# A change to a kernel

A Trainium2 kernel in raw Bass. Each change is traced through the code before it is run; then its result is given, and at the end why.

## The inputs

From the reference program:

~~~python
D_MODEL = 1024
BATCH = 1
SEQ = 256
DEPTH = 1
CTX_LEN = 256
GRID_W = 64
A_HEADS = 4
A_DK = 128
A_DV = 128
A_KW = A_HEADS * A_DK
A_VW = A_HEADS * A_DV
A_CHUNK = 64
B_GROUPS = 4
B_GW = 128
B_W = B_GROUPS * B_GW
B_CHUNK = 2 * GRID_W
D_FF = -(-8 * D_MODEL // (3 * 256)) * 256
N_MOD = 6
EPS = 1e-6
CTX_STATE_COLS = 2 * A_KW + A_VW
SPLIT_IDX = (A_KW, 2 * A_KW, 2 * A_KW + A_VW, 3 * A_KW + A_VW, 3 * A_KW + 2 * A_VW,
             3 * A_KW + 2 * A_VW + B_W, 3 * A_KW + 2 * A_VW + 2 * B_W,
             3 * A_KW + 2 * A_VW + 2 * B_W + D_MODEL)
IN_COLS = 3 * A_KW + 2 * A_VW + 2 * B_W + 2 * D_MODEL
DEPTH_2 = 2
N_MIXERS = 2
N_SB_LAYERS = (DEPTH_2 + 1) // 2
N_MLA_LAYERS = DEPTH_2 // 2
Q_BLOCK = 128
SB_HEADS = 16
SB_HEAD_DIM = D_MODEL // SB_HEADS
MLA_HEADS = 16
MLA_Q_LORA = 256
MLA_KV_LORA = 128
MLA_NOPE_DIM = 64
MLA_ROPE_DIM = 32
MLA_V_DIM = 64
ROPE_THETA = 10000.0
D_FF_2 = 2816
FFN_RESIDUAL_WEIGHT = 0.5
N_NORMS_PER_LAYER = 6
def setup_inputs(seed=0):
    out = dict(first_inputs(seed))
    for name, value in second_inputs(seed + 1).items():
        if name != "x":
            out[name + "_2"] = value
    return out
def setup_inputs(seed=0):
    import zlib
    import numpy as np
    out = dict(_drawn_inputs(seed))
    spreads = {}
    factors = {'ctx': 4.762,
     'c_ctx': 6.229,
     'b_mod': 3.159,
     'g_norm_a': 2.827,
     'ln_v_g': 5.714,
     'ln_v_b': 36.357,
     'b_s': 3.184,
     'mla_q_norm_2': 3.235}
    for name, (base, spread) in spreads.items():
        noise = np.random.default_rng([zlib.crc32(name.encode()), seed]).standard_normal(out[name].shape)
        drawn = base * np.exp(spread * noise) if base else spread * noise
        out[name] = __import__('jax').numpy.asarray(drawn.astype(out[name].dtype))
    for name, factor in factors.items():
        out[name] = (out[name] * factor).astype(out[name].dtype)
    return out
~~~

## The kernel

This version passes the check below. Parts that the changes do not touch are left out, as marked.

~~~python
from contextlib import ExitStack
import concourse.bass as bass
from concourse import mybir
F32 = mybir.dt.float32
F32R = mybir.dt.float32r
I32 = mybir.dt.int32
ALU = mybir.AluOpType
ACT = mybir.ActivationFunctionType
AX = mybir.AxisListType.X
P = 128
T = 256
D = 1024
KD = D // P
# ... lines 14 to 19 left out
C_ID, C_ONE, C_TRI, C_NEG, C_INV, C_SGN, C_SEL, C_END = 0, 128, 256, 384, 640, 641, 642, 644
S_CC, S_BMOD, S_GMIX, S_GFFN, S_GFIN, S_GNA, S_LBG, S_NG2, S_QN, S_KVN, S_END = (
    0, 16, 64, 72, 80, 88, 89, 105, 201, 203, 204)
class Lane:
    def __init__(self, eng, sem):
        self.eng, self.sem, self.n, self.met = eng, sem, 0, {}
    def wait(self, *marks):
        for m in marks:
            if not m:
                continue
            if isinstance(m, list):
                self.wait(*m)
                continue
            sem, value = m
            if self.met.get(id(sem), 0) < value:
                self.met[id(sem)] = value
                self.eng.wait_ge(sem, value)
    def do(self, fn, *marks):
        self.wait(*marks)
        self.n += 1
        fn(self.eng).then_inc(self.sem, 1)
        return self.mark
    def quiet(self, fn, *marks):
        self.wait(*marks)
        fn(self.eng)
    @property
    def mark(self):
        return (self.sem, self.n)
class Slot:
    def __init__(self, t):
        self.t, self.busy = t, []
class Turn:
    def __init__(self, slots):
        self.slots, self.i = slots, 0
    def next(self):
        s = self.slots[self.i % len(self.slots)]
        self.i += 1
        return s
# ... lines 58 to 86 left out
def build(nc, a, out, stop=None):
    plan = weight_plan()
    ctx = ExitStack()
    with ctx:
# ... lines 91 to 97 left out
        def sem(name):
            return ctx.enter_context(nc.semaphore(name))
        CST = fixed("CST", C_END)
        SM = fixed("SM", S_END)
        X = fixed("X", KD * T, shape=[P, KD, T])
# ... lines 103 to 107 left out
        MOD = fixed("MOD", 96, shape=[P, 48, 2])
        VEC = fixed("VEC", 64)
        LBV = fixed("LBV", 48)
        NG2H = fixed("NG2H", 96)
# ... lines 112 to 114 left out
        RB = Turn([Slot(fixed(f"RB{i}", T)) for i in range(2)])
# ... lines 116 to 118 left out
        TA = Turn([Slot(fixed(f"TA{i}", T)) for i in range(2)])
        TB = Turn([Slot(fixed(f"TB{i}", T)) for i in range(2)])
        TC = Turn([Slot(fixed(f"TC{i}", T)) for i in range(2)])
        mr_at = (base[0] + 31) // 32 * 32
        COS = fixed("COS", T)
# ... lines 124 to 126 left out
        KB = 1024
        def ph(name, kb, shape, dt=F32):
            return at(name, shape, PB + int(kb * KB), dt)
        BANKS = Turn([Slot(ctx.enter_context(nc.psum_tensor(f"PS{i}", [P, 512], F32))) for i in range(8)])
        PE = Lane(nc.tensor, sem("s_pe"))
        AC = Lane(nc.scalar, sem("s_act"))
        DV = Lane(nc.vector, sem("s_dve"))
        PO = Lane(nc.gpsimd, sem("s_pool"))
# ... lines 135 to 145 stand in the diff
        TRI = CST[:, C_TRI:C_TRI + 128]
        NEGM = CST[:, C_NEG:C_NEG + 256]
        loaded, raw_slot, raw_free, order = {}, {}, {}, []
        split_slot, halves, consumed = {}, {}, {}
        nsplit = 0
        sidx = {}
        for j, (_, _, _, sp) in enumerate(plan):
            if sp:
# ... lines 154 to 157 left out
        def pump():
            moved = True
            while moved:
                moved = False
                j = state["load"]
                if j < len(plan) and (j < NRAW or (j - NRAW) in raw_free):
                    src, i, cols, _ = plan[j]
                    r = j % NRAW
                    SP.quiet(lambda e, r=r, c=cols, s=a[src][i]:
                             e.dma_start(RAW[r][:, 0:c], s).then_inc(s_raw[r], 16),
                             raw_free.get(j - NRAW))
                    loaded[j] = (s_raw[r], 16 * (j // NRAW + 1))
                    state["load"] += 1
                    moved = True
                s = state["split"]
                if s < nsplit:
                    j = at_split[s]
                    if j in loaded and (s < NSPLIT or (s - NSPLIT) in consumed):
                        free = consumed.get(s - NSPLIT)
                        c = plan[j][2]
                        r, h = RAW[j % NRAW], s % NSPLIT
                        for x0, x1 in ((0, c // 2), (c // 2, c)):
                            hi = AC.do(lambda e: e.activation(WH[h][:, x0:x1], r[:, x0:x1], ACT.Copy),
                                       loaded[j], free)
                            lo = DV.do(lambda e: e.tensor_tensor(
                                WL[h][:, x0:x1], r[:, x0:x1], WH[h][:, x0:x1].bitcast(F32), ALU.subtract),
                                hi, free)
                        halves[j] = (WH[h], WL[h], [hi, lo])
                        raw_free[j] = [hi, lo]
                        state["split"] += 1
                        moved = True
        def take(kind):
            j = state["use"]
            assert plan[j][0] == kind, (plan[j], kind)
            state["use"] += 1
            pump()
            if plan[j][3]:
                return j, *halves[j]
            return j, RAW[j % NRAW], None, [loaded[j]]
        def done(j):
            if plan[j][3]:
                consumed[sidx[j]] = PE.mark
            else:
                raw_free[j] = PE.mark
        def mm3(out_, lh, ll, rh, rl, first, last, signal, marks=()):
            PE.wait(*marks)
# ... lines 204 to 208 left out
            PE.quiet(f)
            return None
        def project(w, wl, cols, kt, xh, xl, out_, marks):
            for k in range(kt):
                lo, hi_ = cols(k)
                m = mm3(out_, w[:, lo:hi_], wl[:, lo:hi_], xh[:, k, :], xl[:, k, :], k == 0, k == kt - 1,
                        k == kt - 1, marks if k == 0 else ())
            return m
        def pair(kind, xh, xl, ready, kt=KD, marks=()):
            j, w, wl, wm = take(kind)
            b = BANKS.next()
            ms = []
            for t in range(2):
                ms.append(project(w, wl, lambda k, t=t: (k * 256 + t * 128, k * 256 + t * 128 + 128), kt, xh, xl,
# ... lines 223 to 230 stand in the diff
                xh, xl = self.xh, self.xl
                for (j, w, wl, wm), b in zip(self.got, self.banks):
                    PE.wait(wm, ready, b.busy)
                    for t in range(2):
                        o_ = b.t[:, t * T:(t + 1) * T]
                        if self.tokens:
                            l, ll = (x[:, k, t * P:(t + 1) * P] for x in (xh, xl))
                            rh, rl = (x[:, k * 256:k * 256 + 256] for x in (w, wl))
                            ops = ((l, rh), (ll, rh), (l, rl))
                        else:
                            l, ll = (x[:, k * 256 + t * P:k * 256 + t * P + P] for x in (w, wl))
                            ops = ((l, xh[:, k, :]), (l, xl[:, k, :]), (ll, xh[:, k, :]))
                        last = k == KD - 1
                        for z, (lhs, rhs) in enumerate(ops):
                            f = lambda e: e.matmul(o_, lhs, rhs, start=(k == 0 and t == 0 and z == 0),
# ... lines 246 to 252 stand in the diff
            g = ByK(kinds, xh, xl, tokens)
            for k in range(KD):
                g.run(k, ready[k])
            return g.banks
        def barrier():
            marks = [PE.mark, AC.mark, DV.mark, PO.mark]
            for lane in (PE, AC, DV, PO):
                lane.wait(*marks)
        class Norm:
            def __init__(self, lane=DV):
                self.acc, self.n, self.last, self.lane = ACC.next(), 0, None, lane
            def add(self, src, marks):
                q = SQ.next() if self.n else self.acc
                dst = q.t
                m = AC.do(lambda e: e.activation(dst[:, 0:T], src, ACT.Square), marks, q.busy)
                if self.n:
                    acc = self.acc.t
                    self.last = self.lane.do(lambda e: e.tensor_tensor(acc[:, :], acc[:, :], dst[:, :], ALU.add),
                                             m, self.last)
                    q.busy = [self.last]
                else:
                    self.last = m
                self.n += 1
                return m
            def sums(self, dim):
                acc, b = self.acc.t, BANKS.next()
                self.b = b
                PE.wait(self.last, b.busy, const)
                for t in range(2):
                    f = lambda e: e.matmul(b.t[:, t:t + 1], acc[:, t * P:(t + 1) * P], ONE[:, 0:1],
                                           start=True, stop=True)
                    m = PE.do(f) if t else PE.quiet(f)
                self.acc.busy = [m]
                rs, self.rt, self.dg = RS.next(), RT.next(), DG.next()
                rt, dg = self.rt, self.dg
                self.m = AC.do(lambda e: e.activation(rs.t[:, :], b.t[:, 0:2], ACT.Sqrt, bias=EPSV, scale=1.0 / dim),
                               m, rs.busy)
                self.r = DV.do(lambda e: e.reciprocal(rt.t[:, :], rs.t[:, :]), self.m, rt.busy)
                rs.busy = [self.r]
                for t in range(2):
                    self.g = DV.do(lambda e: e.tensor_scalar(dg.t[:, t * P:(t + 1) * P], IDN, rt.t[:, t:t + 1], None,
                                                             ALU.mult), self.r, dg.busy)
                rt.busy = [self.r, self.g]
            def spread(self, copy=True):
                b, dg = self.b, self.dg
                m = PE.do(lambda e: e.matmul(b.t[:, 0:T], ONE, dg.t[:, :], start=True, stop=True), self.g, self.m)
                dg.busy = [m]
                if not copy:
                    return b, m
                rb = RB.next()
                m = AC.do(lambda e: e.activation(rb.t[:, :], b.t[:, 0:T], ACT.Copy), m, rb.busy)
                b.busy = [m]
                return rb, m
            def finish(self, dim):
# ... lines 307 to 317 stand in the diff
        PIV = VEC[:, 61:62]
# ... lines 319 to 327 stand in the diff
        def rope_tables():
            POS, ANG, NN, NM = (ph(n, 68 + i, [P, T], I32 if i == 0 else F32)
                                for i, n in enumerate(("POS", "ANG", "NN", "NM")))
            d = load_small(POS[:, :], a["pos"].to_broadcast([P, T]))
            d = DV.do(lambda e: e.tensor_copy(ANG[:, :], POS[:, :]), d)
            d = DV.do(lambda e: e.tensor_scalar(ANG[:, :], ANG[:, :], CST[:, C_INV:C_INV + 1], None, ALU.mult), d)
            d = DV.do(lambda e: e.tensor_scalar(NN[:, :], ANG[:, :], 0.15915494309189535, 12582912.0, ALU.mult,
                                                ALU.add), d)
            d = DV.do(lambda e: e.tensor_scalar(NM[:, :], NN[:, :], 12582912.0, None, ALU.subtract), d)
            for c in (6.28125, 0.0019340515136718750, 1.2556659146e-06):
                d = DV.do(lambda e: e.scalar_tensor_tensor(ANG[:, :], NM[:, :], -c, ANG[:, :], ALU.mult, ALU.add), d)
            d = DV.do(lambda e: e.tensor_scalar(ANG[:, :], ANG[:, :], 3.1415925, -3.1415925, ALU.min, ALU.max), d)
            m = AC.do(lambda e: e.activation(SIN[:, :], ANG[:, :], ACT.Sin), d)
            m2 = AC.do(lambda e: e.activation(NN[:, :], ANG[:, :], ACT.Abs), d)
            m2 = AC.do(lambda e: e.activation(COS[:, :], NN[:, :], ACT.Sin, bias=PIV, scale=-1.0), m2)
            return [DV.do(lambda e: e.tensor_scalar(SIN[:, :], SIN[:, :], CST[:, C_SGN:C_SGN + 1], None, ALU.mult), m),
                    m2]
        silc = AC.do(lambda e: e.activation(SILC[:, :], SM[:, S_CC:S_CC + 16], ACT.Silu))
# ... lines 346 to 352 stand in the diff
            while mod_rows:
                i, mr, nr, ready = mod_rows.pop(0)
                b = BANKS.next()
                PE.wait(ready, b.busy)
                for t in range(2):
                    f = lambda e: e.matmul(b.t[:, 2 * t:2 * t + 2], mr.t[0:nr, t * P:(t + 1) * P],
                                           CST[0:nr, C_SEL:C_SEL + 2], start=True, stop=True)
                    m = PE.do(f) if t else PE.quiet(f)
                mr.busy = [m]
                m = DV.do(lambda e: e.tensor_tensor(
                    MOD[:, 2 * i:2 * i + 2, :], b.t[:, 0:4].rearrange("p (a b) -> p a b", a=2),
                    SM[:, S_BMOD + 2 * i:S_BMOD + 2 * i + 2].unsqueeze(2).to_broadcast([P, 2, 2]), ALU.add), m)
                b.busy = [m]
            return m
        def mods(n):
            for _ in range(n):
                j, w, wl, wm = take("mod")
                b = BANKS.next()
                PE.wait(wm, silc, b.busy)
                nr = 2 if wl is None else 4
                for k in range(KD):
                    c = slice(k * 256, k * 256 + 256)
                    last = k == KD - 1
                    if wl is None:
                        f = lambda e: e.matmul(b.t[0:2, 0:T], SILC[:, 2 * k:2 * k + 2], w[:, c],
                                               start=(k == 0), stop=last)
                    else:
                        PE.quiet(lambda e: e.matmul(b.t[0:4, 0:T], SILH[:, k, :], w[:, c], start=(k == 0),
                                                    stop=False))
                        f = lambda e: e.matmul(b.t[0:4, 0:T], SILH[:, k, :], wl[:, c], start=False,
                                               stop=last)
                    m = PE.do(f) if last else PE.quiet(f)
                done(j)
                mods_finish()
                mr = MR.next()
                m = DV.do(lambda e: e.tensor_copy(mr.t[0:nr, :], b.t[0:nr, 0:T]), m, mr.busy)
# ... lines 389 to 394 stand in the diff
        d = DV.do(lambda e: e.tensor_tensor(L(0), g0, g1, ALU.max))
        DV.do(lambda e: e.tensor_tensor(L(1), g0, L(0), ALU.subtract), d)
        d = DV.do(lambda e: e.tensor_tensor(L(2), g1, L(0), ALU.subtract), d)
        m = AC.do(lambda e: e.activation(LBV[:, 8:24], LBV[:, 8:24], ACT.Exp), d)
        d = DV.do(lambda e: e.tensor_tensor(L(0), L(1), L(2), ALU.add), m)
        d = DV.do(lambda e: e.reciprocal(L(3), L(0)), d)
        d = DV.do(lambda e: e.tensor_tensor(L(4), L(1), L(3), ALU.mult), d)
# ... lines 402 to 449 stand in the diff
        VTC = ph("VTC", 52, [P, 2, 512])
        Q = ph("Q", 56, [P, 4, T])
        VB = ph("VB", 60, [P, 2, 512])
        S0 = ph("S0", 64, [P, 8, P])
        O = ph("O", 68, [P, 4, T])
        GA = ph("GA", 16, [P, 8, T])
        GB = ph("GB", 24, [P, 8, T])
# ... lines 457 to 478 stand in the diff
                m = mm3(out_, xh[:, k, t * P:(t + 1) * P], xl[:, k, t * P:(t + 1) * P], cols(w, k), cols(wl, k),
                        k == 0, k == kt - 1, k == kt - 1, marks if k == 0 else ())
            return m
        c256 = lambda w, k: w[:, k * 256:k * 256 + 256]
        vm = []
        for c in range(2):
            j, w, wl, wm = take("win")
            for src, (xh, xl, rd, dst) in enumerate(((HH, HL, hx, VTX), (HCH, HCL, hc, VTC))):
                b = BANKS.next()
                for t in range(2):
                    m = tokens(w, wl, xh, xl, KD, t, b.t[:, t * T:(t + 1) * T], c256, [wm, rd, b.busy])
                if src:
                    done(j)
                m = AC.do(lambda e, dst=dst, c=c: e.activation(
# ... lines 493 to 497 left out
        def plain(dst, kind, col, marks=()):
# ... lines 499 to 506 left out
        def vb_chunk(c):
            j, w, wl, wm = take("win")
# ... lines 509 to 535 left out
        def transposed(src, dst, hs, marks, busy=()):
            b = BANKS.next()
            PE.wait(marks, b.busy)
# ... lines 539 to 547 left out
        LG = ph("LG", 16, [P, 4, T])
        PF = ph("PF", 20, [P, 4, T])
# ... lines 550 to 560 left out
        HV = VEC[:, 44:60]
# ... lines 562 to 568 left out
        def gla_terms(dr, first):
# ... lines 570 to 579 left out
            d1 = DV.do(lambda e: e.tensor_scalar(HV, tot, 0.5, None, ALU.mult), p1, use["hv"])
            a2 = AC.do(lambda e: e.activation(AV, tot, ACT.Exp), p1, use["av"])
            if dr:
                d2 = DV.do(lambda e: e.tensor_tensor(LG[:, :, :], PF[:, :, :], LG[:, :, :], ALU.subtract), p1)
# ... lines 584 to 588 left out
            sg = 1.0 if dr == 0 else -1.0
# ... lines 590 to 602 left out
        def gla_scores(dr, u, first):
            b = BANKS.next()
            PE.wait(u["d4"], u["d5"], b.busy)
# ... lines 606 to 626 left out
        def gla_states(dr, u):
            b3 = [BANKS.next() for _ in range(3)]
            PE.wait(u["kt"], [b.busy for b in b3], vm)
# ... lines 630 to 652 left out
        def gla_out(dr, u):
            b2 = [BANKS.next(), BANKS.next()]
            PE.wait(b2[0].busy, b2[1].busy, u["g"], u["d8"], u["pm"])
            for h in range(4):
                for n in range(4):
# ... lines 658 to 661 left out
                    o_ = b2[n % 2].t[:, c:c + 64]
# ... lines 663 to 678 left out
        for dr in range(2):
            b = BANKS.next()
            PE.wait(kcm, b.busy, vm)
# ... lines 682 to 692 left out
        ogm, um, gam, gbm = [], [], [], []
# ... lines 694 to 696 left out
        mods(2)
        gla_states(0, u0)
        ogm.append(plain(OG, "win", 2, fc_read))
        mods(1)
        gla_out(0, u0)
        u1 = gla_terms(1, [])
        mods(1)
        um.append(plain(UU, "win", 0, fc_read))
        gla_scores(1, u1, [])
        mods(2)
        gla_states(1, u1)
        um.append(plain(UU, "win", 2, fc_read))
        mods(1)
        gla_out(1, u1)
# ... lines 711 to 776 stand in the diff
        for which, (kind, g_, rd) in enumerate((("wpa", GA, [ah, al]), ("wpb", GB, [bh, bl]))):
            for c in range(2):
                j, w, wl, wm = take(kind)
                for t2 in range(2):
                    b = BANKS.next()
                    for t in range(2):
                        col = (2 * t2 + t) * P
                        m = project(w, wl, lambda k, col=col: (k * 512 + col, k * 512 + col + P), 4,
                                    AH[:, 4 * which:4 * which + 4, :], AL[:, 4 * which:4 * which + 4, :],
                                    b.t[:, t * T:(t + 1) * T], [wm, rd, b.busy])
                    mt = 4 * c + 2 * t2
                    v = b.t[:, :].rearrange("p (a b) -> p a b", a=2)
                    if which == 0:
                        d = DV.do(lambda e, mt=mt, v=v: e.tensor_tensor(MG[:, mt:mt + 2, :], v, GA[:, mt:mt + 2, :],
                                                                        ALU.mult), m, m3)
                        b.busy = [d]
                    else:
# ... lines 794 to 798 left out
                        mh, ml = halves_of(MG[:, mt:mt + 2, :], MH[:, mt:mt + 2, :], ML[:, mt:mt + 2, :], d)
                done(j)
                pump()
        n2 = Norm()
        for c in range(4):
            j, b, ms = pair("wo", MH, ML, [mh, ml])
            done(j)
            for t in range(2):
                mt = 2 * c + t
                d = DV.do(lambda e, mt=mt, t=t: e.scalar_tensor_tensor(
                    X[:, mt, :], b.t[:, t * T:(t + 1) * T], MOD[:, 16 + mt, 0:1], X[:, mt, :], ALU.mult, ALU.add),
                    ms[t])
                n2.add(X[:, mt, :], d)
# ... lines 812 to 826 stand in the diff
                nn.sums(D)
            AC.quiet(lambda e: e.preload_act_table_set("silu_and_others"))
            marks, pend = [], None
            def low_half(c, tc, h):
                low = DV.do(lambda e: e.tensor_tensor(GL[:, c, :], tc.t[:, :], GH[:, c, :].bitcast(F32),
                                                      ALU.subtract), h)
                tc.busy = [h, low]
                marks.append([h, low])
            ms = [None, None]
            for c in range(FT):
                if c < 2:
                    b = banks[c]
                    m = b.done
                    if c == 0:
                        j, b2, m2 = pair(kind, XH, XL, ready[-1])
                        done(j)
                        if nn:
                            rb, rbm = nn.spread()
# ... lines 845 to 850 left out
                ta, tb, tc = TA.next(), TB.next(), TC.next()
# ... lines 852 to 868 left out
                pend = (c, tc, h)
# ... lines 870 to 873 left out
        def ffn_down(kind, ready, each):
            for mt in range(KD):
                b = BANKS.next()
                for half in range(2):
                    j, w, wl, wm = take(kind)
# ... lines 879 to 907 left out
        n2 = Norm()
# ... lines 909 to 915 left out
        def collect(layer, i, half):
            n = Norm()
            marks = {}
            def each(mt, src, m):
# ... lines 920 to 924 left out
        def residual(n, marks, layer, i):
            n.sums(D)
            rb, rbm = n.spread(copy=False)
            nn = Norm(PO) if layer is not None else None
            last, pend = [], None
            def low_half(k, h):
                low = DV.do(lambda e: e.scalar_tensor_tensor(XL[:, k, :], X[:, k, :], G2(layer, i, k),
                                                             XH[:, k, :].bitcast(F32), ALU.mult, ALU.subtract), h)
                last.append([h, low])
            def scaled(k):
                ta = TA.next()
                d = DV.do(lambda e: e.tensor_tensor(ta.t[:, :], FG[:, k, :], rb.t[:, 0:T], ALU.mult), rbm, marks[k],
                          ta.busy)
                return ta, d
            nxt = scaled(0)
            for k in range(KD):
                ta, d0 = nxt
# ... lines 942 to 945 left out
                if layer is not None:
# ... lines 947 to 950 left out
                    pend = (k, h)
# ... lines 952 to 957 left out
        def ffn2(layer, first, xs, n2):
            rd = ffn_up("up2", xs, n2)
            n, marks, each = collect(layer, 1 if first else 5, True)
# ... lines 961 to 965 left out
        def project_out(kind, AHt, ALt, rd, layer, group):
            AC.quiet(lambda e: e.preload_act_table_set("sqrt_and_others"))
            n, marks, each = collect(layer, 3, False)
# ... lines 969 to 980 left out
        n, marks = ffn2(0, True, xs, n2)
        n2, xs = residual(n, marks, 0, 2)
        VT = ph("VT", 16, [P, 2, 1024])
        OH = ph("OH", 24, [P, 8, T], F32R)
        OL = ph("OL", 32, [P, 8, T], F32R)
# ... lines 986 to 998 left out
        for c in range(4):
            if c < 2:
                b, m = vb[c], vb[c].done
            else:
                j, w, wl, wm = take("sbv")
# ... lines 1004 to 1007 left out
                if c == 2:
                    rb, rbm = n2.spread()
# ... lines 1010 to 1015 left out
        rt.busy = [v]
        def sb_scores(qk, e_, ready):
# ... lines 1018 to 1020 left out
            PE.wait(ready, b.busy)
# ... lines 1022 to 1045 left out
        def sb_mid(b, sp, g):
            PE.wait(g, nu)
# ... lines 1048 to 1064 left out
        def sb_back(ob, h, aw, g):
            p0 = 64 * (h % 2)
            PE.wait(g, vts, ob.busy if h % 2 == 0 else [])
# ... lines 1068 to 1074 left out
        def heads_out(ob, pr, m):
            h = AC.do(lambda e: e.activation(OH[:, pr, :], ob.t[:, 0:T], ACT.Copy), m)
            low = DV.do(lambda e: e.tensor_tensor(OL[:, pr, :], ob.t[:, 0:T], OH[:, pr, :].bitcast(F32),
# ... lines 1078 to 1116 left out
        n, marks = project_out("sbo", OH, OL, oready, 0, group)
        n2, xs = residual(n, marks, 0, 4)
        n, marks = ffn2(0, False, xs, n2)
        n2, xs = residual(n, marks, 1, 0)
        rope = rope_tables()
        n, marks = ffn2(1, True, xs, n2)
        n2, xs = residual(n, marks, 1, 2)
        VT1 = ph("VT1", 16, [P, 2, 1024])
        OH = ph("OH1", 24, [P, 8, T], F32R)
        OL = ph("OL1", 32, [P, 8, T], F32R)
# ... lines 1127 to 1138 left out
        j, w, wl, wm = take("mla2")
# ... lines 1140 to 1142 left out
        rb, rbm = n2.spread()
# ... lines 1144 to 1154 left out
        rb.busy = [d]
# ... lines 1156 to 1173 left out
        def rotate(dst, n, marks, eng=None):
# ... lines 1175 to 1186 left out
        j, w, wl, wm = take("mlakv")
# ... lines 1188 to 1230 left out
        def mla_scores(h):
            b = BANKS.next()
            PE.wait(qfm[h], kfm[h // 2], krc, b.busy)
# ... lines 1234 to 1259 left out
        def mla_mid(sx, d):
            b = BANKS.next()
            PE.wait(d, b.busy)
# ... lines 1263 to 1270 left out
        def mla_back(ob, h, pt, c):
            p0 = 64 * (h % 2)
            PE.wait(c, vts, ob.busy if h % 2 == 0 else [])
# ... lines 1274 to 1309 left out
        n, marks = project_out("mlao", OH, OL, oready, 1, group)
        n2, xs = residual(n, marks, 1, 4)
        n, marks = ffn2(1, False, xs, n2)
        _, last = residual(n, marks, None, None)
        SP.quiet(lambda e: e.dma_start(out, X[:, :, :]).then_inc(s_out, 16), last)
        SP.wait((s_out, 16))
# ... lines 1316 to 1333 left out
    win = g["w_in"][0]
# ... lines 1335 to 1337 left out
    win = np.concatenate(parts, axis=1)
    cst = np.zeros((P, C_END), np.float32)
# ... lines 1340 to 1348 left out
    small = np.concatenate(
        [cc, vec(g["b_mod"][0]), vec(g["g_mix"][0]), vec(g["g_ffn"][0]), vec(g["g_final"]), vec(g["g_norm_a"][0]),
         vec(g["lb_gamma"].reshape(-1)), vec(g["norm_g_2"].reshape(-1)), vec(g["mla_q_norm_2"][0]),
         vec(g["mla_kv_norm_2"][0])], axis=1)
# ... lines 1353 to 1395 left out
~~~

## The check

Each version is built for the chip and then run in the instruction-level simulator with its race detector on. The run must end, and the outputs must be finite and agree with the reference within bounds. A version can fail by a data race, a semaphore race, a deadlock, NaN or inf, wrong values, a read of memory that it has not written, or a refusal by the build. The simulator fills memory that was never written with NaN and refuses most reads of bytes that still belong to an earlier tile.

## Change 1, to the kernel above

~~~diff
--- before.py
+++ after.py
@@ -135,11 +135,12 @@
         SP = Lane(nc.sync, sem("s_sp"))
         s_raw = [sem(f"s_raw{i}") for i in range(NRAW)]
         s_in = sem("s_in")
+        s_const, s_ctx, s_x = sem("s_const"), sem("s_ctx"), sem("s_x")
         s_out = sem("s_out")
         ins = [0]
-        def load_small(dst, src, lane=AC, s=None):
+        def load_small(dst, src):
             ins[0] += 16
-            lane.quiet(lambda e, d=dst, r=src: e.dma_start(d, r).then_inc(s_in, 16))
+            AC.quiet(lambda e, d=dst, r=src: e.dma_start(d, r).then_inc(s_in, 16))
             return (s_in, ins[0])
         IDN = CST[:, C_ID:C_ID + 128]
         ONE = CST[:, C_ONE:C_ONE + 128]
@@ -223,8 +224,8 @@
                                   b.t[:, t * T:(t + 1) * T], [wm, ready, b.busy]))
             return j, b, [ms[1], ms[1]]
         class ByK:
-            def __init__(self, kinds, xh, xl, tokens=False):
-                self.got = [take(kind) for kind in kinds]
+            def __init__(self, kinds, xh, xl, tokens=False, got=None, keep=False):
+                self.got, self.keep = got or [take(kind) for kind in kinds], keep
                 self.banks = [BANKS.next() for _ in kinds]
                 self.xh, self.xl, self.tokens = xh, xl, tokens
             def run(self, k, ready):
@@ -246,7 +247,8 @@
                                                    stop=(last and z == 2), skip_group_check=True)
                             if last and t == 1 and z == 2:
                                 b.done = PE.do(f)
-                                done(j)
+                                if not self.keep:
+                                    done(j)
                             else:
                                 PE.quiet(f)
         def by_k(kinds, xh, xl, ready, tokens=False):
@@ -307,11 +309,14 @@
                 self.sums(dim)
                 rb, m = self.spread()
                 return rb, self.rt, m, self.r
-        const = load_small(CST[:, :], a["cst"], SP)
-        small = load_small(SM[:, :], a["small"], SP)
+        SP.quiet(lambda e: e.dma_start(SM[:, :], a["small"]).then_inc(s_const, 16))
+        SP.quiet(lambda e: e.dma_start(CST[:, :], a["cst"]).then_inc(s_const, 16))
+        const = (s_const, 32)
+        pump()
         XC = ph("XC", 80, [P, KD, T])
-        cin = load_small(XC[:, :, :], a["ctx"], SP)
-        xin = load_small(X[:, :, :], a["x"], SP)
+        SP.quiet(lambda e: e.dma_start(X[:, :, :], a["x"]).then_inc(s_x, 16))
+        SP.quiet(lambda e: e.dma_start(XC[:, :, :], a["ctx"]).then_inc(s_ctx, 16))
+        xin, cin = (s_x, 16), (s_ctx, 16)
         ROW = ph("ROW", 72, [P, 3, 512])
         WST = ph("WST", 78, [P, 4, P])
         EPSV = VEC[:, 60:61]
@@ -319,9 +324,8 @@
         DV.do(lambda e: e.memset(EPSV, EPS))
         epsb = DV.do(lambda e: e.memset(PIV, 1.5707963267948966))
         AC.wait(epsb)
-        pump()
         for lane in (AC, DV, PE):
-            lane.wait(xin)
+            lane.wait(const)
         for i in range(3):
             row = load_small(ROW[:, i, :], a["rows"][i:i + 1, :].to_broadcast([P, 512]))
         row = load_small(WST[:, :, :], a["wst"])
@@ -346,7 +350,6 @@
         c2 = SILC[:, :].rearrange("p (k c) -> p k c", c=2)
         silc = AC.do(lambda e: e.activation(SILH[:, :, 0:2], c2, ACT.Copy), silc)
         silc = DV.do(lambda e: e.tensor_tensor(SILH[:, :, 2:4], c2, SILH[:, :, 0:2].bitcast(F32), ALU.subtract), silc)
-        g2h = DV.do(lambda e: e.tensor_scalar(NG2H[:, :], SM[:, S_NG2:S_NG2 + 96], 0.5, None, ALU.mult))
         mod_rows = []
         def mods_finish():
             m = None
@@ -389,6 +392,60 @@
                 b.busy = [m]
                 mod_rows.append((plan[j][1], mr, nr, m))
                 pump()
+        HH = ph("HH", 0, [P, KD, T], F32R)
+        HL = ph("HL", 8, [P, KD, T], F32R)
+        HCH = ph("HCH", 16, [P, KD, T], F32R)
+        HCL = ph("HCL", 24, [P, KD, T], F32R)
+        AC.quiet(lambda e: e.preload_act_table_set("sqrt_and_others"))
+        mods(2)
+        nx, nc_ = Norm(), Norm()
+        for k in range(KD):
+            nx.add(X[:, k, :], xin)
+        mods(2)
+        nx.sums(D)
+        for k in range(KD):
+            nc_.add(XC[:, k, :], cin)
+        mods(1)
+        rx = nx.spread()
+        nc_.sums(D)
+        mods(1)
+        rc = nc_.spread()
+        mods(2)
+        modm = mods_finish()
+        def scale_of(dst, gcol, mcol, which, marks):
+            d = DV.do(lambda e: e.tensor_scalar(VEC[:, dst:dst + 8], MOD[:, mcol:mcol + 8, which], 1.0, None,
+                                                ALU.add), marks)
+            return DV.do(lambda e: e.tensor_tensor(VEC[:, dst:dst + 8], VEC[:, dst:dst + 8], SM[:, gcol:gcol + 8],
+                                                   ALU.mult), d)
+        va = scale_of(0, S_GMIX, 8, 0, modm)
+        vc = scale_of(8, S_GMIX, 8, 1, modm)
+        def halves_of(tmp, dh, dl, marks_h=(), marks_l=()):
+            h = AC.do(lambda e: e.activation(dh, tmp, ACT.Copy), marks_h)
+            low = DV.do(lambda e: e.tensor_tensor(dl, tmp, dh.bitcast(F32), ALU.subtract), h, marks_l)
+            return [h, low]
+        def modulated(src, r, av, mcol, which, dh, dl, marks, each=None):
+            ready, pend = [], []
+            def scaled(k):
+                ta = TA.next()
+                d = DV.do(lambda e: e.scalar_tensor_tensor(ta.t[:, :], src[:, k, :], VEC[:, av + k:av + k + 1],
+                                                           r[0].t[:, 0:T], ALU.mult, ALU.mult), r[1], marks, ta.busy)
+                h = AC.do(lambda e: e.activation(dh[:, k, :], ta.t[:, :], ACT.Identity,
+                                                 bias=MOD[:, mcol + k, which:which + 1]), d)
+                return ta, h
+            pend = scaled(0)
+            for k in range(KD):
+                ta, h = pend
+                if k + 1 < KD:
+                    pend = scaled(k + 1)
+                low = DV.do(lambda e: e.scalar_tensor_tensor(dl[:, k, :], ta.t[:, :], MOD[:, mcol + k, which:which + 1],
+                                                             dh[:, k, :].bitcast(F32), ALU.add, ALU.subtract), h)
+                ta.busy = [h, low]
+                ready.append([h, low])
+            r[0].busy = [low]
+            return ready
+        hxs = modulated(X, rx, 0, 0, 0, HH, HL, [va])
+        hcs = modulated(XC, rc, 8, 0, 1, HCH, HCL, [vc])
+        hx, hc = hxs[-1], hcs[-1]
         g0 = SM[:, S_LBG:S_LBG + 8]
         g1 = SM[:, S_LBG + 8:S_LBG + 16]
         L = lambda i: LBV[:, 8 * i:8 * i + 8]
@@ -402,48 +459,7 @@
         lbm = DV.do(lambda e: e.tensor_scalar(L(5), L(4), -1.0, 1.0, ALU.mult, ALU.add), d)
         LB = lambda i: LBV[:, 32 + i:33 + i]
         OMLB = lambda i: LBV[:, 40 + i:41 + i]
-        HH = ph("HH", 0, [P, KD, T], F32R)
-        HL = ph("HL", 8, [P, KD, T], F32R)
-        HCH = ph("HCH", 16, [P, KD, T], F32R)
-        HCL = ph("HCL", 24, [P, KD, T], F32R)
-        def norm_of(src, marks):
-            n = Norm()
-            for k in range(KD):
-                n.add(src[:, k, :], marks)
-            return n.finish(D)
-        rc = norm_of(XC, [])
-        rx = norm_of(X, [])
-        AC.quiet(lambda e: e.preload_act_table_set("sigmoid_and_others"))
-        mods(8)
-        modm = mods_finish()
-        def scale_of(dst, gcol, mcol, which, marks):
-            d = DV.do(lambda e: e.tensor_scalar(VEC[:, dst:dst + 8], MOD[:, mcol:mcol + 8, which], 1.0, None,
-                                                ALU.add), marks)
-            return DV.do(lambda e: e.tensor_tensor(VEC[:, dst:dst + 8], VEC[:, dst:dst + 8], SM[:, gcol:gcol + 8],
-                                                   ALU.mult), d)
-        va = scale_of(0, S_GMIX, 8, 0, modm)
-        vc = scale_of(8, S_GMIX, 8, 1, modm)
-        def halves_of(tmp, dh, dl, marks_h=(), marks_l=()):
-            h = AC.do(lambda e: e.activation(dh, tmp, ACT.Copy), marks_h)
-            low = DV.do(lambda e: e.tensor_tensor(dl, tmp, dh.bitcast(F32), ALU.subtract), h, marks_l)
-            return [h, low]
-        def modulated(src, r, av, mcol, which, dh, dl, marks):
-            ready = []
-            for k in range(KD):
-                ta, tb = TA.next(), TB.next()
-                d = DV.do(lambda e, k=k: e.scalar_tensor_tensor(ta.t[:, :], src[:, k, :], VEC[:, av + k:av + k + 1],
-                                                                r[0].t[:, :], ALU.mult, ALU.mult), r[2], marks, ta.busy)
-                d = DV.do(lambda e, k=k: e.tensor_scalar(tb.t[:, :], ta.t[:, :], MOD[:, mcol + k, which:which + 1], None,
-                                                         ALU.add), d, tb.busy)
-                ta.busy = [d]
-                h, low = halves_of(tb.t[:, :], dh[:, k, :], dl[:, k, :], d)
-                tb.busy = [h, low]
-                ready.append([h, low])
-            return ready
-        hx = modulated(X, rx, 0, 0, 0, HH, HL, [va])[-1]
-        hc = modulated(XC, rc, 8, 0, 1, HCH, HCL, [vc])[-1]
-        rx[0].busy = [hx]
-        rc[0].busy = [hc]
+        g2h = DV.do(lambda e: e.tensor_scalar(NG2H[:, :], SM[:, S_NG2:S_NG2 + 96], 0.5, None, ALU.mult))
         FX = ph("FX", 32, [P, 8, T])
         FC = ph("FC", 40, [P, 8, T])
         VTX = ph("VTX", 48, [P, 2, 512])
@@ -457,22 +473,22 @@
         OG = ph("OG", 40, [P, 4, T])
         UU = ph("UU", 44, [P, 4, T])
         fmark = {}
-        for c in range(4):
-            j, w, wl, wm = take("win")
-            for src, (xh, xl, rd, dst) in enumerate(((HH, HL, hx, FX), (HCH, HCL, hc, FC))):
-                b = BANKS.next()
-                for t in range(2):
-                    m = project(w, wl, lambda k, t=t: (k * 256 + t * 128, k * 256 + t * 128 + 128), KD, xh, xl,
-                                b.t[:, t * T:(t + 1) * T], [wm, rd, b.busy])
-                if src:
-                    done(j)
-                m = AC.do(lambda e, dst=dst, c=c: e.activation(
-                    dst[:, 2 * c:2 * c + 2, :], b.t[:, :].rearrange("p (a b) -> p a b", a=2), ACT.Sigmoid), m)
-                b.busy = [m]
-                for t in range(2):
-                    i = 2 * c + t
-                    fmark[(src, i)] = DV.do(lambda e, dst=dst, i=i: e.tensor_scalar(
-                        dst[:, i, :], dst[:, i, :], OMLB(i), LB(i), ALU.mult, ALU.add), m, lbm)
+        for c0 in (0, 2):
+            got = None
+            for src, (xh, xl, rd, dst) in enumerate(((HH, HL, hxs, FX), (HCH, HCL, hcs, FC))):
+                grp = ByK(["win"] * 2, xh, xl, got=got, keep=(src == 0))
+                got = grp.got
+                for k in range(KD):
+                    grp.run(k, rd[k])
+                for z, b in enumerate(grp.banks):
+                    c = c0 + z
+                    m = AC.do(lambda e: e.activation(
+                        dst[:, 2 * c:2 * c + 2, :], b.t[:, :].rearrange("p (a b) -> p a b", a=2), ACT.Sigmoid), b.done)
+                    b.busy = [m]
+                    for t in range(2):
+                        i = 2 * c + t
+                        fmark[(src, i)] = DV.do(lambda e: e.tensor_scalar(
+                            dst[:, i, :], dst[:, i, :], OMLB(i), LB(i), ALU.mult, ALU.add), m, lbm)
             pump()
         def tokens(w, wl, xh, xl, kt, t, out_, cols, marks):
             for k in range(kt):
@@ -711,66 +727,84 @@
         gla_free = [use["lg"], use["dd"], DV.mark]
         gam.append(plain(GA, "win", 0, gla_free))
         om = u1["o"]
-        head_norms = []
-        for c in range(1, 8):
+        AH = ph("AH", 80, [P, 8, T], F32R)
+        AL = ph("AL", 88, [P, 8, T], F32R)
+        SG = ph("SG", 96, [P, 4, T])
+        DG4 = ph("DG4", 100, [P, 4, T])
+        GV = ph("GV", 64, [P, 2, 512])
+        GU = ph("GU", 48, [P, 4, T])
+        ST = ph("ST", 52, [P, 48])
+        def gates():
             mods(1)
+            c = len(gam) + len(gbm)
             if c < 4:
                 gam.append(plain(GA, "win", 2 * c, []))
             else:
                 gbm.append(plain(GB, "win", 2 * (c - 4), []))
-            if c < 5:
-                h = c - 1
-                n = Norm()
-                n.add(O[:, h, :], om)
-                n.sums(P)
-                head_norms.append(n)
-            if 2 <= c < 6:
-                h = c - 2
-                rb, m = head_norms[h].spread()
-                d = DV.do(lambda e: e.scalar_tensor_tensor(O[:, h, :], O[:, h, :], SM[:, S_GNA:S_GNA + 1], rb.t[:, :],
-                                                           ALU.mult, ALU.mult), m, om)
-                rb.busy = [d]
-        om = d
-        barrier()
-        AH = ph("AH", 0, [P, 8, T], F32R)
-        AL = ph("AL", 8, [P, 8, T], F32R)
-        SG = ph("SG", 80, [P, 4, T])
-        m = AC.do(lambda e: e.activation(SG[:, :, :], OG[:, :, :], ACT.Sigmoid))
-        m3 = AC.do(lambda e: e.activation(GA[:, :, :], GA[:, :, :], ACT.Sigmoid))
-        m3 = AC.do(lambda e: e.activation(GB[:, :, :], GB[:, :, :], ACT.Sigmoid))
-        d = DV.do(lambda e: e.tensor_tensor(SG[:, :, :], SG[:, :, :], OG[:, :, :], ALU.mult), m)
+        gates()
+        m = AC.do(lambda e: e.activation(SG[:, :, :], O[:, :, :], ACT.Square), om)
+        b = BANKS.next()
+        PE.wait(m, b.busy)
+        for h in range(4):
+            for t in range(2):
+                f = lambda e: e.matmul(b.t[:, 2 * h + t:2 * h + t + 1], SG[:, h, t * P:(t + 1) * P],
+                                       ONE[:, 0:1], start=True, stop=True)
+                m = PE.do(f) if (h == 3 and t == 1) else PE.quiet(f)
+        m = AC.do(lambda e: e.activation(ST[:, 24:32], b.t[:, 0:8], ACT.Sqrt, bias=EPSV, scale=1.0 / P), m)
+        b.busy = [m]
+        d = DV.do(lambda e: e.reciprocal(ST[:, 32:40], ST[:, 24:32]), m)
+        for z in range(8):
+            dg = DV.do(lambda e: e.tensor_scalar(DG4[:, z // 2, (z % 2) * P:(z % 2 + 1) * P], IDN,
+                                                 ST[:, 32 + z:33 + z], None, ALU.mult), d)
+        gv = AC.do(lambda e: e.activation(GV[:, :, :], VB[:, :, :], ACT.Gelu_apprx_tanh))
+        gu = AC.do(lambda e: e.activation(GU[:, :, :], UU[:, :, :], ACT.Gelu_apprx_tanh))
+        for t in range(2):
+            d = DV.do(lambda e: e.bn_stats(ST[:, 6 * t:6 * t + 6], GV[:, t, :]), gv)
+            d = DV.do(lambda e: e.bn_aggr(ST[:, 12 + 2 * t:14 + 2 * t], ST[:, 6 * t:6 * t + 6]), d)
+        m = AC.do(lambda e: e.activation(ST[:, 16:18], ST[:, 13:17:2], ACT.Sqrt, bias=EPSV, scale=1.0), d)
+        d = DV.do(lambda e: e.reciprocal(ST[:, 18:20], ST[:, 16:18]), m)
+        sg = AC.do(lambda e: e.activation(SG[:, :, :], OG[:, :, :], ACT.Sigmoid), m)
+        gates()
+        for t in range(2):
+            b = BANKS.next()
+            m = PE.do(lambda e: e.matmul(b.t[:, :], ONE, DG4[:, 2 * t:2 * t + 2, :].rearrange("p a b -> p (a b)"),
+                                         start=True, stop=True), dg, b.busy)
+            o_ = O[:, 2 * t:2 * t + 2, :]
+            om = DV.do(lambda e: e.scalar_tensor_tensor(o_, o_, SM[:, S_GNA:S_GNA + 1],
+                                                        b.t[:, :].rearrange("p (a b) -> p a b", a=2), ALU.mult,
+                                                        ALU.mult), m, om)
+            b.busy = [om]
+        for t in range(2):
+            d1 = DV.do(lambda e: e.tensor_scalar(GV[:, t, :], GV[:, t, :], ST[:, 12 + 2 * t:13 + 2 * t],
+                                                 ST[:, 18 + t:19 + t], ALU.subtract, ALU.mult), d)
+            d1 = DV.do(lambda e: e.tensor_tensor(GV[:, t, :], GV[:, t, :], ROW[:, 0, :], ALU.mult), d1, row)
+            d1 = DV.do(lambda e: e.tensor_tensor(GV[:, t, :], GV[:, t, :], ROW[:, 1, :], ALU.add), d1)
+        gates()
+        d = DV.do(lambda e: e.tensor_tensor(SG[:, :, :], SG[:, :, :], OG[:, :, :], ALU.mult), sg, ogm)
         d = DV.do(lambda e: e.tensor_tensor(O[:, :, :], O[:, :, :], SG[:, :, :], ALU.mult), d, om)
         ah, al = halves_of(O[:, :, :], AH[:, 0:4, :], AL[:, 0:4, :], d)
-        GV = ph("GV", 84, [P, 2, 512])
-        GU = ph("GU", 88, [P, 4, T])
-        ST = ph("ST", 92, [P, 24])
-        m = AC.do(lambda e: e.activation(GV[:, :, :], VB[:, :, :], ACT.Gelu_apprx_tanh))
-        m2 = AC.do(lambda e: e.activation(GU[:, :, :], UU[:, :, :], ACT.Gelu_apprx_tanh))
-        for t in range(2):
-            d = DV.do(lambda e, t=t: e.bn_stats(ST[:, 6 * t:6 * t + 6], GV[:, t, :]), m)
-            d = DV.do(lambda e, t=t: e.bn_aggr(ST[:, 12 + 2 * t:14 + 2 * t], ST[:, 6 * t:6 * t + 6]), d)
-        m = AC.do(lambda e: e.activation(ST[:, 16:18], ST[:, 13:17:2], ACT.Sqrt, bias=EPSV, scale=1.0), d)
-        d = DV.do(lambda e: e.reciprocal(ST[:, 18:20], ST[:, 16:18]), m)
-        for t in range(2):
-            d1 = DV.do(lambda e, t=t: e.tensor_scalar(GV[:, t, :], GV[:, t, :], ST[:, 12 + 2 * t:13 + 2 * t],
-                                                      ST[:, 18 + t:19 + t], ALU.subtract, ALU.mult), d)
-            d1 = DV.do(lambda e, t=t: e.tensor_tensor(GV[:, t, :], GV[:, t, :], ROW[:, 0, :], ALU.mult), d1, row)
-            d1 = DV.do(lambda e, t=t: e.tensor_tensor(GV[:, t, :], GV[:, t, :], ROW[:, 1, :], ALU.add), d1)
+        gates()
         for g in range(4):
             b = BANKS.next()
             PE.wait(d1, row, b.busy)
             for n in range(2):
-                f = lambda e, n=n, g=g: e.matmul(b.t[:, n * P:(n + 1) * P], GV[:, n, g * P:(g + 1) * P],
-                                                 WST[:, g, :], start=True, stop=True)
+                f = lambda e: e.matmul(b.t[:, n * P:(n + 1) * P], GV[:, n, g * P:(g + 1) * P],
+                                       WST[:, g, :], start=True, stop=True)
                 m = PE.do(f) if n else PE.quiet(f)
             ta = TA.next()
-            d2 = DV.do(lambda e, g=g: e.tensor_tensor(
+            d2 = DV.do(lambda e: e.tensor_tensor(
                 ta.t[:, :].rearrange("p (a b) -> p a b", a=2), b.t[:, 0:T].rearrange("p (a b) -> p a b", a=2),
                 ROW[:, 2, g * P:(g + 1) * P].unsqueeze(1).to_broadcast([P, 2, P]), ALU.add), m, ta.busy)
             b.busy = [d2]
-            d2 = DV.do(lambda e, g=g: e.tensor_tensor(GU[:, g, :], GU[:, g, :], ta.t[:, :], ALU.mult), d2, m2)
+            d2 = DV.do(lambda e: e.tensor_tensor(GU[:, g, :], GU[:, g, :], ta.t[:, :], ALU.mult), d2, gu)
             ta.busy = [d2]
+        gates()
         bh, bl = halves_of(GU[:, :, :], AH[:, 4:8, :], AL[:, 4:8, :], d2)
+        gates()
+        m3 = AC.do(lambda e: e.activation(GA[:, :, :], GA[:, :, :], ACT.Sigmoid), gam)
+        gates()
+        mods_finish()
+        m3 = AC.do(lambda e: e.activation(GB[:, :, :], GB[:, :, :], ACT.Sigmoid), gbm)
         MG = ph("MG", 32, [P, 8, T])
         MH = ph("MH", 48, [P, 8, T], F32R)
         ML = ph("ML", 56, [P, 8, T], F32R)
@@ -812,15 +846,14 @@
             b.busy = [d]
             pump()
         vf = scale_of(40, S_GFFN, 32, 0, [])
-        r2 = n2.finish(D)
-        barrier()
+        n2.sums(D)
+        r2 = n2.spread(copy=False)
         XH = ph("XH", 0, [P, KD, T], F32R)
         XL = ph("XL", 8, [P, KD, T], F32R)
         GH = ph("GH", 16, [P, FT, T], F32R)
         GL = ph("GL", 38, [P, FT, T], F32R)
         FG = ph("FG", 60, [P, KD, T])
         hx2 = modulated(X, r2, 40, 24, 0, XH, XL, [vf])
-        r2[0].busy = [hx2]
         def ffn_up(kind, ready, nn):
             banks = by_k([kind] * 2, XH, XL, ready)
             if nn:
~~~

### Trace

1. Hunks in order.
   - Semaphores `s_const`, `s_ctx`, `s_x` are added; `load_small` is fixed to `AC` and `s_in`.
   - `ByK` gains `got` and `keep`.
   - Start loads move to the new semaphores, with an earlier `pump()`; lanes wait on `const`, not `xin`.
   - The opening norms interleave with `mods`; `modulated` is pipelined over `TA` and uses `ACT.Identity` with a bias.
   - `LBV` work and `g2h` move later.
   - The FX/FC projection goes through `ByK` in pairs.
   - The gate and head-norm block is rewritten: AH 80, AL 88, SG 96, DG4 100, GV 64, GU 48, ST 52 (KiB). A barrier goes.
   - `n2.finish` becomes `sums` plus `spread(copy=False)`; the second barrier goes.

2. Start loads. SM and CST each add 16 to `s_const`, and the only wait value is 32, so no partial count is used. `s_x` and `s_ctx` carry one DMA each. `s_in` now runs 16, 32, 48 for ROW and 64 for WST; `row` keeps (s_in, 64), the full total. The next increment, `pos`, is issued on AC much later, after DV and PE have met 64 and AC has waited on their work. SP issues SM, CST, the RAW loads, X, XC. Later RAW loads may wait for splits, whose loads were issued before them. No cycle appears.

3. X and XC without the common wait. `nx.add(X[:, k, :], xin)` makes AC wait for 16, and `nc_.add` does so for `cin`. DV reads X in `modulated` only after `r[1]`, the AC copy of the spread, which follows PE sums of AC's squares. The reads of XC have the same chain. AC reads SM in `silc` after `const`; DV and PE also wait on it.

4. Two live norms. Can `nc_` overwrite the accumulator or bank of `nx`? The `nc_` adds come after `nx.sums`, which sets `self.acc.busy`; even a single accumulator slot would hold. `nx.sums` takes a bank, one `mods(1)` takes one or two more, then `nx.spread` reuses the first and sets its busy mark. That is well under eight turns. `nc_.sums` follows `nx.spread`, so RS, RT and DG carry their marks. The two RB slots go to `rx` and `rc`.

5. MOD contents. Calls are 2+2+1+1+2 = 8, then `mods_finish`; each row fills two columns, so MOD[0:16] is complete. Shift is columns 0 to 7 and scale 8 to 15, matching `modulated(..., 0, ...)` and `scale_of(..., 8, ...)`. The plan order is unchanged, since eight `mod` blocks still precede `win`.

6. `modulated` by hand. k=0 uses TA0; `scaled(1)` uses TA1; low 0 then sets TA0.busy; in trip 1 `scaled(2)` takes TA0 with that mark. The last trip, k=7, calls no new `scaled`. `dh = ta + bias`, and `dl = (ta + bias) - dh`, the same split as before. AC's bias read of MOD follows `d`, a DV mark after `va`. `r[0].busy = [low]` covers every DV read of the spread.

7. ByK pairs. For c0=0, src 0 takes two `win` blocks and keeps them; src 1 receives `got` and calls `done` on both. c0=2 does the same, so four blocks are used and released only after their last reader. Sigmoid waits `b.done` and sets `b.busy`. Start is set only at k=0, t=0, z=0 in a bank; the t=1 columns find clear bits and overwrite, as the Trainium skill's PSUM page describes for disjoint columns.

8. Gate counts. `gam` starts with one entry; seven `gates()` calls give c = 1 to 7: GA columns 2, 4, 6 and GB columns 0, 2, 4, 6. GA is full after the third call, before its Sigmoid after the sixth; GB's Sigmoid follows the seventh with `gbm`. The last pending mod row is finished by then.

9. New overlays with the barrier gone. SG, written by AC, waits `om`, the end of `gla_out(1)`. GV lies on S0 (64 to 68), GU on VTX (48 to 52), ST on VTC (52). Their old readers are state and output matmuls and, for S0, DV's state updates, all ahead of `om`, and AC has waited `om` before any of these writes. AH and AL at 80 to 96 are written after `d`, past `om`; XC was finished long before. Tenants of 80 to 104 in the left-out lines, and the size of the region up to 104 KiB, cannot be checked.

10. Does `gu` read UU without `um`? Both UU projections come before `gla_out(1)`. If DV writes them, the larger DV count in `om` covers them. If AC writes them, later AC marks (the weight splits) reach DV before `om`. The writer stands in left-out lines; either printed chain orders it. OG has the same history, with `ogm` also given to DV.

11. Head norms. Column 2h+t of the bank receives each sum; `ST[24:32]`, then `ST[32:40]`, feed DG4[z//2, (z%2)*P], so z = 2h+t agrees. The spread for t covers heads 2t and 2t+1: 2 × 256 = 512 fp32, one bank. AC rewrites SG with Sigmoid after its Sqrt had waited for PE's reads of SG. DV overwrites O after PE, hence after AC's Square. Its operation has one PSUM input, which is legal. ST ranges 0-12, 12-16, 16-20, 24-40 do not meet, and 13:17:2 picks the two variances. `d` still names the second reciprocal when the GV loop uses it.

12. Merge and second barrier. `m3` is the later AC mark and covers both sigmoids. MH at 48 is written by AC after `d`, beyond the DV read of GU in `bl`; ML at 56 follows DV's wait on `gv`, so VB is free. XH and XL at 0 to 16 overlay HH and HL, read by PE; `r[1]` is the PE mark of the spread, after all those matmuls, and AC waits DV's `d`, which waits it. The spread bank is held until `low`, with no bank taken between. GH and GL overlay GA, GB, MG, MH and ML, all read before that PE mark or by earlier DV work.

13. Forecast. No fault follows from the printed lines. The riskiest new access is XH over HH without the barrier, closed by `r[1]` in `scaled`. What remains is the hidden tenants and the limit near 104 KiB. A pass is expected.

Verdict before the run: it passes the check (chance of passing: 77 in 100).

### Result

The version passed the check.

## Why change 1 passed

A near version failed with a data race:

~~~text
RaceCondition: Single-core race (core 0)
READ(GB_511) without proper synchronization with prior op WRITE(GB_511) which is Activation instruction #179, but this READ is only synchronized with Activation instructions through #178.
Prior Instruction I-3158 : ACT Activation wait:S[s_pe]>=118 out=[dt.float32@GB_511_set+1024:[[2048, 128], [1, 512]]] in=[dt.float32@PS6_set:[[512, 128], [1, 512]], 0, 1, 0] func=ActivationFunctionType.Copy  update:S[s_act]++1
Current Instruction I-3272 : ACT Activation out=[dt.float32@GB_511_set:[[2048, 128], [1, 2048]]] in=[dt.float32@GB_511_set:[[2048, 128], [1, 2048]], 0, 1, 0] func=ActivationFunctionType.Sigmoid  update:S[s_act]++1
~~~

From that version to this one:

~~~diff
--- before.py
+++ after.py
@@ -802,8 +802,8 @@
         bh, bl = halves_of(GU[:, :, :], AH[:, 4:8, :], AL[:, 4:8, :], d2)
         gates()
-        m3 = AC.do(lambda e: e.activation(GA[:, :, :], GA[:, :, :], ACT.Sigmoid))
+        m3 = AC.do(lambda e: e.activation(GA[:, :, :], GA[:, :, :], ACT.Sigmoid), gam)
         gates()
         mods_finish()
-        m3 = AC.do(lambda e: e.activation(GB[:, :, :], GB[:, :, :], ACT.Sigmoid))
+        m3 = AC.do(lambda e: e.activation(GB[:, :, :], GB[:, :, :], ACT.Sigmoid), gbm)
         MG = ph("MG", 32, [P, 8, T])
         MH = ph("MH", 48, [P, 8, T], F32R)
~~~

The weakest place is the pair of in-place Sigmoids over GA and GB. In the earlier kernel they stood right after `barrier()`, where AC waits on the marks of PE, AC, DV and PO, `AC.mark` included. Change 1 removes that barrier and places the GB Sigmoid shortly after the last `gates()` call.

The near version had the same Sigmoid without `gbm`. Its message names the pair: I-3158, an ACT Copy from PSUM writing GB at element 1024 for 512 elements, and I-3272, the ACT Sigmoid over all 2048. Element 1024 is column 4, the `gates()` call with c = 6. The Sigmoid was synchronized with Activation instructions only through #178, and the write is #179.

The message bears out the deciding rule: a read on ACT of bytes that an earlier ACT instruction wrote needs a wait or an explicit drain, because queue order does not count. The Trainium skill's VectorE page agrees for same-engine read-after-write and gives a ScalarE case.

Here `AC.do(..., gbm)` waits on the mark of each GB projection, and `gam` does so for GA. The near run did not report GA, whose Sigmoid came first. Later waits on AC likely covered it already, so `gbm` is the part the message shows to be needed. The pass settles nothing about the chip.

The trace in hindsight. The forecast was right. Step 8 came closest: "GB's Sigmoid follows the seventh with `gbm`". It counted the calls correctly, but did not say that the mark replaces the removed barrier against an ACT-after-ACT read. Step 13 put the greatest risk at XH over HH instead, so the real risk was only partly reasoned out.



Step 9 rested on left-out lines for other tenants and the space up to 104 KiB; the build and run settle both in the simulator. Step 10 argued from two possible writers of UU, whose writing line is left out; the clean run settles that no race was reported there.

To carry over. When a barrier that waited on an engine's own mark is removed, check each in-place operation after it for a wait on the marks of that same engine's earlier writes, as `gbm` gives the GB Sigmoid here.
